# A change to a kernel

A Trainium2 kernel in Tile for eight cores. Each change is traced through the code before it is run; then its result is given, and at the end why.

## The inputs

From the reference program:

~~~python
D_MODEL = 2048
BATCH = 1
SEQ = 256
DEPTH = 1
HEAD_DIM = 128
MIX_WIDTH = D_MODEL
NSA_HEADS = MIX_WIDTH // 2 // HEAD_DIM
NSA_KV_GROUPS = 2
NSA_HPG = NSA_HEADS // NSA_KV_GROUPS
MOBA_HEADS = MIX_WIDTH // 2 // HEAD_DIM
CMP_LEN = 32
CMP_STRIDE = 16
CMP_HIDDEN = HEAD_DIM
SEL_LEN = 64
SEL_TOPK = 16
WINDOW = 512
MOBA_BLOCK = 256
MOBA_TOPK = 3
D_FF = 4 * D_MODEL
ROPE_THETA = 10000.0
EPS = 1e-6
NSA_Q_CHUNK = 64
MOBA_Q_CHUNK = 16
NSA_Q_W = NSA_HEADS * HEAD_DIM
NSA_KV_W = NSA_KV_GROUPS * HEAD_DIM
NSA_GATE_W = 3 * NSA_HEADS
MOBA_W = MOBA_HEADS * HEAD_DIM
IN_WIDTHS = (NSA_Q_W,) + (NSA_KV_W,) * 6 + (NSA_GATE_W, MOBA_W, MOBA_W, MOBA_W)
IN_COLS = sum(IN_WIDTHS)
kernel_name = 'hymba_nsa_moba_sandwich_adaln_block'
_drawn_inputs = setup_float32
def setup_float32(seed: int = 0) -> dict:
    key = jax.random.key(0)
    ks = jax.random.split(key, 18)
    nrm = lambda k, shape, s: jax.random.normal(k, shape, jnp.float32) * s
    L = DEPTH
    return {
        'x': nrm(ks[0], (BATCH, SEQ, D_MODEL), 1.0),
        'c': nrm(ks[1], (BATCH, D_MODEL), 1.0),
        'w_ada': nrm(ks[2], (L, D_MODEL, 6 * D_MODEL), 0.5 * D_MODEL ** -0.5),
        'b_ada': nrm(ks[3], (L, 6 * D_MODEL), 0.01),
        'pre_norm_mix': 1.0 + nrm(ks[4], (L, D_MODEL), 0.05),
        'post_norm_mix': 1.0 + nrm(ks[5], (L, D_MODEL), 0.05),
        'w_in': nrm(ks[6], (L, D_MODEL, IN_COLS), D_MODEL ** -0.5),
        'cmp_k_pos': nrm(ks[7], (L, CMP_LEN, HEAD_DIM), 0.1),
        'cmp_k_w1': nrm(ks[8], (L, CMP_LEN * HEAD_DIM, CMP_HIDDEN), (CMP_LEN * HEAD_DIM) ** -0.5),
        'cmp_k_w2': nrm(ks[9], (L, CMP_HIDDEN, HEAD_DIM), CMP_HIDDEN ** -0.5),
        'cmp_v_pos': nrm(ks[10], (L, CMP_LEN, HEAD_DIM), 0.1),
        'cmp_v_w1': nrm(ks[11], (L, CMP_LEN * HEAD_DIM, CMP_HIDDEN), (CMP_LEN * HEAD_DIM) ** -0.5),
        'cmp_v_w2': nrm(ks[12], (L, CMP_HIDDEN, HEAD_DIM), CMP_HIDDEN ** -0.5),
        'w_o': nrm(ks[13], (L, MIX_WIDTH, D_MODEL), MIX_WIDTH ** -0.5),
        'pre_norm_ffn': 1.0 + nrm(ks[14], (L, D_MODEL), 0.05),
        'post_norm_ffn': 1.0 + nrm(ks[15], (L, D_MODEL), 0.05),
        'w_up': nrm(ks[16], (L, D_MODEL, D_FF), D_MODEL ** -0.5),
        'w_down': nrm(ks[17], (L, D_FF, D_MODEL), D_FF ** -0.5),
    }
def setup_float32(seed=0):
    import zlib
    import numpy as np
    out = dict(_drawn_inputs(seed))
    spreads = {}
    factors = {'b_ada': 3.394,
     'pre_norm_mix': 4.004,
     'post_norm_mix': 3.463,
     'cmp_k_pos': 8.0,
     'cmp_v_pos': 9.184,
     'pre_norm_ffn': 3.57,
     'post_norm_ffn': 3.918}
    for name, (base, spread) in spreads.items():
        noise = np.random.default_rng([zlib.crc32(name.encode()), seed]).standard_normal(out[name].shape)
        drawn = base * np.exp(spread * noise) if base else spread * noise
        out[name] = __import__('jax').numpy.asarray(drawn.astype(out[name].dtype))
    for name, factor in factors.items():
        out[name] = (out[name] * factor).astype(out[name].dtype)
    return out
def setup_inputs():
    return {k: jnp.asarray(v).astype(jnp.bfloat16) for k, v in setup_float32(0).items()}
~~~

## The kernel

This version passes the check below.

~~~python
import math
import ml_dtypes
import numpy as np
import concourse.bass as bass
from concourse import mybir
from concourse.libnrt import (
    TRN2_NUM_CORES_PER_NODE as NODE,
    PhysicalAddress,
    get_dma_mask_from_physical,
    logical_to_physical_core_id,
)
from concourse.kernels.custom_comms.operand import DstId, remote_transfer
BF = mybir.dt.bfloat16
F32 = mybir.dt.float32
AF = mybir.ActivationFunctionType
ALU = mybir.AluOpType
AX = mybir.AxisListType
ENG = mybir.EngineType
D = 2048
T = 256
DH = 128
EPS = 1e-6
NEG = -1e30
INV_RT_D = 1.0 / math.sqrt(D)
KV0, QM0, VM0 = 1024, 2584, 4632
def input_shard_spec():
    ax = ("core_a", "core_b", "hbm")
    return {"w_up": (None, None, ax), "w_down": (None, ax, None)}
def _routes(logical, node4, dsts, per):
    src = logical_to_physical_core_id(logical, node4, trn_type="TRN2")
    base = logical - logical % 8
    cand = [(d, logical_to_physical_core_id(base + d, node4, trn_type="TRN2")) for d in dsts]
    taken, out = 0, []
    for d, dst in sorted(cand, key=lambda c: get_dma_mask_from_physical(src, c[1]).bit_count()):
        free = get_dma_mask_from_physical(src, dst) & ~taken
        mine = [e for e in range(16) if free >> e & 1][:per]
        assert len(mine) == per
        mask = sum(1 << e for e in mine)
        taken |= mask
        pa = PhysicalAddress.from_phys(dst)
        out.append((d, DstId(rid=pa.rid, pnc=pa.pnc), mask))
    return out
def _tables():
    pos = np.arange(T, dtype=np.float32)
    inv = (10000.0 ** (-np.arange(0, DH, 2, dtype=np.float32) / DH)).astype(np.float32)
    ang = inv[:, None] * pos[None, :]
    cos = np.concatenate([np.cos(ang), np.cos(ang)], 0)
    sin = np.concatenate([-np.sin(ang), np.sin(ang)], 0)
    sc = DH ** -0.5
    rope = np.concatenate([cos, sin], 1).astype(np.float32)
    role = np.zeros((8, 128, 6), np.float32)
    role[0::2] = [1, 0, sc, 0, 0, 1]
    role[1::2] = [0, 1, 1, 0, sc, 0]
    role[6, :, 0:2] = [0, 1]
    p = np.arange(128)
    ident = np.eye(128)
    mask = np.where(p[None, :] <= p[:, None], 0.0, NEG)
    cm = np.zeros((128, 2, 16))
    for qt in range(2):
        for i in range(16):
            cm[:, qt, i] = np.where((16 * i + 31 <= qt * 128 + p) & (i < 15), 0.0, NEG)
    tok = p[:, None] % 16 == np.arange(16)[None, :]
    cb = np.concatenate([ident, mask, cm.reshape(128, 32), tok], 1).astype(ml_dtypes.bfloat16)
    bones = (p[:, None] // 8 == p[None, :] // 8).astype(np.float32)
    return rope, role, cb, bones
def kernel(tc, ins, outs):
    nc = tc.nc
    out = outs[0]
    rope_d, role_d, cb_d, bones_d = (
        nc.inline_tensor(a, name=n) for n, a in zip(["rope_tab", "role_tab", "cb_tab", "bones_tab"], _tables()))
    G = [list(range(8))]
    dep = mybir.DependencyInfo(mybir.DependencyClass.Sync, mybir.DependencyReason.DATA)
    chain = []
    window = [3]
    held = []
    def load(dst, src, small=False):
        h = nc.sync.dma_start(out=dst, in_=src)
        if small:
            return h
        if len(chain) >= window[0]:
            tc.add_manual_dep(h.ins, chain[-window[0]].ins.name, dep, reason="load window")
        while held:
            tc.add_manual_dep(h.ins, held.pop().ins.name, dep, reason="an exchange goes first")
        chain.append(h)
        return h
    with (
        tc.sbuf_pool(name="w", bufs=1) as wp,
        tc.sbuf_pool(name="a", bufs=1) as ap,
        tc.sbuf_pool(name="tmp", bufs=2) as tp,
        tc.sbuf_pool(name="w8", bufs=12) as w8,
        tc.psum_pool(name="pm", bufs=3) as pm,
        tc.psum_pool(name="pss", bufs=3) as ps_s,
        tc.psum_pool(name="pst", bufs=2) as ps_t,
    ):
        modall = ap.tile([128, 8, 4], F32, name="modall")
        modall2 = ap.tile([128, 8, 2], F32, name="modall2")
        modall4 = ap.tile([128, 8, 4], F32, name="modall4")
        modall3 = ap.tile([128, 8, 2], F32, name="modall3")
        kvr = ap.tile([128, 7, 272], BF, name="kvr")
        qkr = ap.tile([128, 4, 256], BF, name="qkr")
        call = ap.tile([128, 8, 32], F32, name="call")
        orx = [[ap.tile([128, 1024], BF, name=f"orx{h}{q}") for q in range(2)] for h in range(2)]
        hrx = [ap.tile([128, 8, 16, 16], BF, name=f"hrx{h}") for h in range(2)]
        drx = [[ap.tile([128, n], BF, name=f"drx{h}{q}") for q, n in enumerate(w_)]
               for h, w_ in enumerate([[1024, 1024], [1024, 512, 512]])]
        frx = [ap.tile([128, 8, 256], BF, name=f"frx{h}") for h in range(2)]
        shared = [modall, modall2, modall3, modall4, kvr, qkr, call, *orx[0], *orx[1], *hrx, *drx[0], *drx[1], *frx]
        nc.scalar.preload_act_table_set("natural_log_exp_and_others")
        for h in range(2):
            nc.gpsimd.memset(frx[h][:], 0.0)
        pid = nc.sync.partition_id()
        par = pid & 1
        pair = (pid >> 1) & 3
        quad = pid & 3
        def vload(dst, n, key):
            nc.sync.dma_start(out=dst[16 * n:16 * n + 16, :], in_=ins[key][0].rearrange("(k f) -> k f", k=16))
        vec1 = wp.tile([36, 128], BF, name="vec1")
        vec2 = wp.tile([56, 128], BF, name="vec2")
        x = w8.tile([128, 2, D], BF, name="w8")
        load(x[:, 0], ins["x"][0, 0:128, :])
        vload(vec1, 0, "c")
        vload(vec1, 1, "pre_norm_mix")
        def bload(dst, row, j):
            nc.sync.dma_start(out=dst[row:row + 2, :],
                              in_=ins["b_ada"][0, bass.ds(pid * 256 + 2048 * j, 256)].rearrange("(i f) -> i f", i=2))
        for j in range(2):
            bload(vec1, 32 + 2 * j, j)
        cb = wp.tile([128, 304], BF, name="cb")
        nc.sync.dma_start(out=cb[:], in_=cb_d[:, :])
        load(x[:, 1], ins["x"][0, 128:256, :])
        ident = cb[:, 0:128]
        cmask = cb[:, 128:256]
        kmask = cb[:, 256:288].rearrange("p (q i) -> p q i", q=2)
        sel = wp.tile([128, 8, 128], BF, name="sel")
        nc.gpsimd.memset(sel[:], 0.0)
        for c in range(8):
            nc.gpsimd.tensor_copy(sel[:, c].rearrange("p (t e) -> p t e", e=8)[:, :, c], cb[:, 288:304])
        wada = {}
        def load_ada(j, cuts=(0, 8, 16)):
            if cuts[0] == 0:
                wada[j] = w8.tile([128, 16, 256], BF, name="w8")
            v = ins["w_ada"][0, :, bass.ds(pid * 256 + 2048 * j, 256)].rearrange("(k p) c -> p k c", p=128)
            for a_, b_ in zip(cuts, cuts[1:]):
                load(wada[j][:, a_:b_], v[:, a_:b_])
        load_ada(0)
        load_ada(1, (0, 8, 13, 16))
        wc = {}
        offs = [pid * 256 + KV0, par * 1024 + pair * 256 + QM0, ((pid + 1) & 1) * VM0 + pair * 256]
        def load_in(s, q):
            if q == 0:
                wc[s] = w8.tile([128, 16, 256], BF, name="w8")
            v = ins["w_in"][0, :, bass.ds(offs[s], 256)].rearrange("(k p) c -> p k c", p=128)
            load(wc[s][:, 8 * q:8 * q + 8], v[:, 8 * q:8 * q + 8])
        xsT = [w8.tile([128, 8, T], F32, name="w8") for _ in range(2)]
        hT = w8.tile([128, 16, T], BF, name="w8")
        load_in(0, 0)
        wu, wd = [], []
        wuv = ins["w_up"][0].rearrange("(k p) c -> p k c", p=128)
        wdv = ins["w_down"][0].rearrange("(k p) c -> p k c", p=128)
        def load_up(n):
            m, q = divmod(n, 2)
            if q == 0:
                wu.append(w8.tile([128, 16, 256], BF, name="w8"))
            load(wu[m][:, 8 * q:8 * q + 8], wuv[:, 8 * q:8 * q + 8, 256 * m:256 * m + 256])
        def load_down():
            n = len(wd)
            w = w8.tile([128, 8, 512], BF, name="w8")
            wd.append(w)
            for q in range(2):
                load(w[:, 4 * q:4 * q + 4], wdv[:, 4 * q:4 * q + 4, 512 * n:512 * n + 512])
        with (
            tc.collective(replica_groups=G, shared_outs=[t[:] for t in shared], sems=26) as cc,
            tc.manual_schedule(engines={ENG.PE, ENG.SP}),
        ):
            sems = iter(cc.sems)
            eps = ap.tile([128, 1], F32, name="eps")
            one = ap.tile([1, 1], BF, name="one")
            ones = ap.tile([128, 128], F32, name="ones")
            csrc = ap.tile([128, 2, 16], F32, name="csrc")
            with tc.manual_schedule(engines={ENG.DVE}):
                nc.vector.memset(eps[:], EPS)
                vpid = nc.vector.partition_id()
                vq = vpid & 3
                vg = ((vpid >> 2) & 1) * 4
                nc.vector.memset(one[:], 1.0)
                nc.vector.memset(ones[:], 1.0)
                nc.vector.memset(csrc[:], 0.0)
            def inv_sqrt(dst, src):
                lg = tp.tile([128, 1], F32, name="lg")
                nc.scalar.activation(lg[:], src, AF.Ln, bias=eps[:])
                nc.scalar.activation(dst, lg[:], AF.Exp, scale=-0.5)
            def gather(dst, src):
                sem = next(sems)
                inc = cc.remote_dma_broadcast_einops(dst, src, remote_sem=sem, repeat="R p f -> S p R f")
                cc.wait_inc(sem, inc, acquire=[dst])
            def alltoall(dst, src):
                sem = next(sems)
                inc = cc.remote_dma_broadcast_einops(dst, src, remote_sem=sem, rearrange="R (S t) f -> S (R t) f",
                                                     sizes={"t": 16})
                cc.wait_inc(sem, inc, acquire=[dst])
            ss = ap.tile([128, 2], F32, name="ss")
            rstd = ap.tile([128, 2], F32, name="rstd")
            diag = ap.tile([128, 2, 128], F32, name="diag")
            rstdB = ap.tile([128, 2, 128], F32, name="rstdB")
            for q in range(2):
                sqx = tp.tile([128, D], BF, name="osrc")
                nc.scalar.activation(sqx[:], x[:, q], AF.Square, scale=INV_RT_D, accum_out=ss[:, q:q + 1])
                inv_sqrt(rstd[:, q:q + 1], ss[:, q:q + 1])
                nc.vector.tensor_scalar(diag[:, q], ident, rstd[:, q:q + 1], None, op0=ALU.mult)
            pv = ps_t.tile([128, 36], BF, name="pt")
            nc.tensor.transpose(pv[:], vec1[:], ident[0:36, 0:36])
            px = {}
            for q in range(2):
                for g in range(2):
                    px[q, g] = (ps_s.tile([128, 8, 128], BF, name="sc") if q and g else pm.tile([128, 8, 128], BF, name="mm"))
                    for k in range(8):
                        nc.tensor.transpose(px[q, g][:, k], x[:, q, 1024 * g + 128 * k:1024 * g + 128 * k + 128], ident)
            vt = ap.tile([128, 36], F32, name="vt")
            nc.vector.tensor_copy(vt[:], pv[:])
            pre_m = vt[:, 16:32]
            ec = ap.tile([128, 16], F32, name="ec")
            nc.scalar.activation(ec[:], vt[:, 0:16], AF.Exp, scale=-1.0)
            nc.vector.tensor_scalar(ec[:], ec[:], 1.0, None, op0=ALU.add)
            nc.vector.reciprocal(ec[:], ec[:])
            sil = ap.tile([128, 16], BF, name="sil")
            nc.vector.tensor_mul(sil[:], ec[:], vt[:, 0:16])
            for q in range(2):
                pb_ = ps_t.tile([128, 128], F32, name="pt")
                nc.tensor.matmul(pb_[:], lhsT=ones[:], rhs=diag[:, q], start=True, stop=True)
                nc.scalar.copy(rstdB[:, q], pb_[:])
                for g in range(2):
                    nc.vector.tensor_mul(xsT[g][:, :, 128 * q:128 * q + 128], px[q, g][:],
                                         rstdB[:, q].unsqueeze(1).broadcast_to([128, 8, 128]))
            def warm(src, widths):
                scratch = pm.tile([128, 512], F32, name="mm")
                for w_ in widths:
                    nc.tensor.matmul(scratch[:, 0:w_], lhsT=ident, rhs=src[:].rearrange("p a b -> p (a b)")[:, 0:w_],
                                     start=True, stop=True)
            def ada(j, wide=44, ks=range(16)):
                pa = ps_t.tile([128, 2, wide], F32, name="pt")
                for i in range(2):
                    for k in ks:
                        blocks(pa[:, i], j, i, [k], ks[0], ks[-1])
                return pa[:, :, 0]
            def blocks(dst, j, i, ks, first=0, last=15):
                for k in ks:
                    nc.tensor.matmul(dst, lhsT=wada[j][:, k, 128 * i:128 * i + 128],
                                     rhs=sil[:, k:k + 1].broadcast_to([128, dst.shape[1]]),
                                     start=(k == first), stop=(k == last))
            ms1 = ap.tile([128, 4], F32, name="ms1")
            pa0 = ps_t.tile([128, 3, 32], F32, name="pt")
            pa1 = ps_t.tile([128, 32], F32, name="pt")
            for i in range(2):
                blocks(pa0[:, i], 0, i, range(16))
            for ks in [range(8), range(8, 13), range(13, 16)]:
                blocks(pa0[:, 2], 1, 0, ks)
                blocks(pa1[:], 1, 1, ks)
            nc.vector.tensor_add(ms1[:, 3:4], pa1[:, 0:1], vt[:, 35:36])
            held.append(nc.vector.tensor_add(ms1[:, 0:3], pa0[:, :, 0], vt[:, 32:35]))
            gather(modall[:], ms1[:])
            warm(x, [512] * 4)
            load_in(0, 1)
            rope = wp.tile([128, 512], F32, name="rope")
            load(rope[:], rope_d[:, :])
            role = wp.tile([128, 6], F32, name="role")
            load(role[:], role_d[bass.ds(pid, 1), :, :].rearrange("o p c -> p (o c)"), small=True)
            cpos = wp.tile([16, 128], BF, name="cpos")
            for s, n in enumerate("kv"):
                load(cpos[8 * s:8 * s + 8, :], ins[f"cmp_{n}_pos"][0, bass.ds(quad * 8, 8), :], small=True)
            load_in(2, 0)
            load_in(2, 1)
            load_in(1, 0)
            load_in(1, 1)
            am = ap.tile([128, 8, 2], F32, name="am")
            nc.vector.scalar_tensor_tensor(am[:], modall[:, :, 2:4], 1.0, pre_m.rearrange("p (r i) -> p r i", i=2),
                                           op0=ALU.add, op1=ALU.mult)
            for k in range(16):
                a_, b_ = am[:, k // 2, k % 2:k % 2 + 1], modall[:, k // 2, k % 2:k % 2 + 1]
                if k % 3 == 1:
                    nc.scalar.activation(hT[:, k], xsT[k // 8][:, k % 8], AF.Identity, scale=a_, bias=b_)
                else:
                    nc.vector.tensor_scalar(hT[:, k], xsT[k // 8][:, k % 8], a_, b_, op0=ALU.mult, op1=ALU.add)
            rtab = []
            for s in range(3):
                rt = wp.tile([128, 2, 256], F32, name=f"rtab{s}")
                nc.gpsimd.tensor_scalar(rt[:, 0], rope[:, 0:256], role[:, 2 * s:2 * s + 1], role[:, 2 * s + 1:2 * s + 2],
                                        op0=ALU.mult, op1=ALU.add)
                nc.gpsimd.tensor_scalar(rt[:, 1], rope[:, 256:512], role[:, 2 * s:2 * s + 1], None, op0=ALU.mult)
                rtab.append(rt)
            ys = {}
            def project(s, between=None):
                y = ap.tile([128, 2, 256], BF, name=f"prj{s}")
                ys[s] = y
                pcs = [pm.tile([128, 256], F32, name="mm") for _ in range(2)]
                steps = [(i, k) for i in range(2) for k in range(16)]
                if s == 0:
                    steps.sort(key=lambda step: step[1])
                for n, (i, k) in enumerate(steps):
                    nc.tensor.matmul(pcs[i][:], lhsT=wc[s][:, k, 128 * i:128 * i + 128], rhs=hT[:, k],
                                     start=(k == 0), stop=(k == 15))
                    if k < 15:
                        continue
                    pc = pcs[i]
                    half = tp.tile([128, 256], F32, name="half")
                    nc.scalar.copy(half[0:64], pc[64:128])
                    nc.scalar.copy(half[64:128], pc[0:64])
                    t1 = tp.tile([128, 256], F32, name="t1")
                    nc.vector.tensor_mul(t1[:], pc[:], rtab[s][:, 0])
                    nc.vector.tensor_mul(half[:], half[:], rtab[s][:, 1])
                    done = nc.vector.tensor_add(y[:, i], t1[:], half[:])
                    if between and i == 0:
                        between()
                return done
            sent = []
            def settle(r):
                if sent:
                    slot, counts, src = sent[0]
                    if counts[r]:
                        cc.wait_inc(slot, counts[r], acquire_for_writing=[src], block_collective=True)
            def arms():
                for arm in tc.SwitchCoreId([ENG.Pool], n=4 * NODE):
                    r = arm.logical % 8
                    settle(r)
                    yield arm, r
            def send(s):
                y = ys[s]
                sem, mine = next(sems), next(sems)
                for arm, r in arms():
                    if s == 0:
                        if r < 7:
                            cc.remote_dma_fused([
                                remote_transfer(dst_ids=[did], dma_engine_mask=m, remote_sem=sem.sem,
                                                src=y[:, d // 4 if r < 6 else 0], dst=kvr[:, r, 0:256])
                                for d, did, m in _routes(arm.logical, arm.node_id_4 & 1, list(range(8)), 2)], local_sem=mine)
                    else:
                        slot = (r & 1) + 2 * (s - 1)
                        cc.remote_dma_fused([
                            remote_transfer(dst_ids=[did], dma_engine_mask=m, remote_sem=sem.sem,
                                            src=y[:, d & 1], dst=qkr[:, slot])
                            for d, did, m in _routes(arm.logical, arm.node_id_4 & 1, [r & 6, r | 1], 8)], local_sem=mine)
                sent[:] = [(mine, [16 if s or r < 7 else 0 for r in range(8)], y[:])]
                cc.wait_inc(sem, 14 if s == 0 else 16, acquire=[kvr[:] if s == 0 else qkr[:, 2 * s - 2:2 * s]],
                            expected_ns=2000)
            held.append(project(0))
            send(0)
            cw1 = wp.tile([128, 2, 8, 128], BF, name="cw1")
            cw2 = wp.tile([128, 2, 128], BF, name="cw2")
            for s, n in enumerate("kv"):
                load(cw2[:, s], ins[f"cmp_{n}_w2"][0], small=True)
                load(cw1[:, s], ins[f"cmp_{n}_w1"][0, bass.ds(quad * 1024, 1024), :].rearrange("(l p) c -> p l c", p=128))
            V = [ap.tile([128, 2, 128], BF, name=f"V{b}") for b in range(3)]
            def values(b, srcv):
                pvt = ps_t.tile([128, 2, 128], BF, name="pt")
                for q in range(2):
                    nc.tensor.transpose(pvt[:, q], srcv[:, 128 * q:128 * q + 128], ident)
                nc.scalar.copy(V[b][:], pvt[:])
            qn, qm = qkr[:, 3], qkr[:, 0]
            keys = [kvr[:, 2], kvr[:, 4], qkr[:, 1]]
            kc = ap.tile([128, 16], BF, name="kc")
            vc = ap.tile([16, 128], BF, name="vc")
            nm = [ap.tile([128, 4], F32, name=f"nm{h}") for h in range(2)]
            sm = [ap.tile([128, 4], F32, name=f"sm{h}") for h in range(2)]
            nm3 = ap.tile([128, 2], F32, name="nm3")
            sm3 = ap.tile([128, 2], F32, name="sm3")
            place, P, PT = {}, {}, {}
            for h in range(2):
                for b in range(4):
                    P[h, b] = ap.tile([128, 128 * (h + 1) if b < 3 else 16], BF, name=f"P{h}{b}")
                    PT[h, b] = ap.tile([128, h + 1, 128], BF, name=f"PT{h}{b}")
            def score(h, b, where):
                w = 128 * (h + 1)
                qs = slice(128 * h, 128 * h + 128)
                place[h, b] = where
                if b < 3:
                    nc.tensor.matmul(where, lhsT=(qm if b == 2 else qn)[:, qs], rhs=keys[b][:, 0:w], start=True, stop=False)
                    nc.tensor.matmul(where[:, w - 128:w], lhsT=ident, rhs=cmask, start=False, stop=True)
                else:
                    nc.tensor.matmul(where, lhsT=qn[:, qs], rhs=kc[:], start=True, stop=False)
                    nc.tensor.matmul(where, lhsT=ident, rhs=kmask[:, h], start=False, stop=True)
            def lows(dst, src):
                nc.vector.tensor_reduce(dst, src, AX.X, ALU.max, negate=True)
            def power(h, b):
                if b < 3:
                    n_, s_ = nm[h][:, b:b + 1], sm[h][:, b:b + 1]
                else:
                    n_, s_ = nm3[:, h:h + 1], sm3[:, h:h + 1]
                nc.scalar.activation(P[h, b][:], place[h, b], AF.Exp, bias=n_, accum_out=s_)
            def weigh(h, b):
                p_ = P[h, b][:]
                if b == 2:
                    nc.vector.tensor_scalar(p_, p_, sm[h][:, 2:3], None, op0=ALU.mult)
                elif b == 3:
                    nc.vector.tensor_scalar(p_, p_, sm3[:, h:h + 1], gt[:, h, 0:1], op0=ALU.mult, op1=ALU.mult)
                else:
                    nc.vector.tensor_scalar(p_, p_, sm[h][:, b:b + 1], gt[:, h, b + 1:b + 2], op0=ALU.mult, op1=ALU.mult)
            def flip(h, b):
                pT = ps_t.tile([128, h + 1, 128], BF, name="pt")
                if b == 3:
                    nc.tensor.transpose(pT[0:16, 0], P[h, b][:], ident)
                    nc.vector.tensor_copy(PT[h, b][0:16, 0], pT[0:16, 0])
                    return
                for k in range(h + 1):
                    nc.tensor.transpose(pT[:, k], P[h, b][:, 128 * k:128 * k + 128], ident)
                if b in (0, 2):
                    nc.scalar.copy(PT[h, b][:], pT[:])
                else:
                    nc.vector.tensor_copy(PT[h, b][:], pT[:])
            def mix(h):
                pn = ps_t.tile([128, 2, 128], F32, name="pt")
                for k in range(h + 1):
                    nc.tensor.matmul(pn[:, 1], lhsT=V[2][:, k], rhs=PT[h, 2][:, k], start=(k == 0), stop=(k == h))
                for b in range(2):
                    for k in range(h + 1):
                        nc.tensor.matmul(pn[:, 0], lhsT=V[b][:, k], rhs=PT[h, b][:, k], start=(b == 0 and k == 0), stop=False)
                nc.tensor.matmul(pn[:, 0], lhsT=vc[:], rhs=PT[h, 3][0:16, 0], start=False, stop=True)
                oT = ap.tile([128, 2, 128], BF, name=f"oT{h}")
                nc.scalar.copy(oT[:], pn[:])
                return oT
            waiting = []
            def out_proj(h, oT, osrc, n, later=False, by=None):
                pw = pm.tile([128, 512], F32, name="mm")
                for s in range(2):
                    nc.tensor.matmul(pw[:], lhsT=oT[:, s], rhs=wo[:, s, 512 * n:512 * n + 512],
                                     start=(s == 0), stop=(s == 1))
                def evacuate():
                    if n % 2:
                        done = nc.scalar.copy(osrc[:, 512 * n:512 * n + 512], pw[:])
                        alltoall(orx[h][n // 2][:], osrc[:, 1024 * (n // 2):1024 * (n // 2) + 1024])
                    elif by is not None:
                        done = by.copy(osrc[:, 512 * n:512 * n + 512], pw[:])
                    else:
                        done = nc.vector.tensor_copy(osrc[:, 512 * n:512 * n + 512], pw[:])
                    return done
                if later:
                    waiting.append(evacuate)
                else:
                    return evacuate()
            wo = w8.tile([128, 2, D], BF, name="w8")
            def load_wo(s, q=None):
                cols = slice(0, D) if q is None else slice(1024 * q, 1024 * q + 1024)
                load(wo[:, s, cols], ins["w_o"][0, bass.ds(pid * 128 + 1024 * s, 128), cols])
            ms2 = ap.tile([128, 2], F32, name="ms2")
            ms4 = ap.tile([128, 4], F32, name="ms4")
            vt2 = ap.tile([128, 56], F32, name="vt2")
            post_m, pre_f, post_f = (vt2[:, 16 * n:16 * n + 16].rearrange("p (r i) -> p r i", i=2) for n in range(3))
            def rows(va, vb, name):
                wide = ap.tile([128, 2, 16, 8], BF, name=name + "w")
                for i in range(2):
                    nc.vector.tensor_mul(wide[:, i], va[:, :, i].unsqueeze(1).broadcast_to([128, 16, 8]),
                                         vb[:, :, i].unsqueeze(1).broadcast_to([128, 16, 8]))
                yield
                pr_ = ps_t.tile([128, 2, 128], BF, name="pt")
                for i in range(2):
                    nc.tensor.transpose(pr_[:, i], wide[:, i].rearrange("p t c -> p (t c)"), ident)
                r_ = ap.tile([128, 256], F32, name=name)
                nc.scalar.copy(r_[:], pr_[:].rearrange("p i f -> p (i f)"))
                yield r_
            def fold(parts, pf=None, only=None):
                if pf is None:
                    pf = ps_s.tile([128, 256], F32, name="sc")
                cols = [p_[:, 256 * c:256 * c + 256] for p_ in parts for c in range(p_.shape[1] // 256)]
                for c in only or range(8):
                    nc.tensor.matmul(pf[:], lhsT=sel[:, c], rhs=cols[c], start=(c == 0), stop=(c == 7))
                return pf
            def sumsq(src, name):
                jk = tp.tile([128, 256], F32, name="jk")
                sq = ap.tile([128, 1], F32, name=name)
                nc.scalar.activation(jk[:], src, AF.Square, scale=INV_RT_D, accum_out=sq[:])
                return sq
            def across(sq, name):
                pq = ps_t.tile([128, 1], F32, name="pt")
                nc.tensor.matmul(pq[:], lhsT=bones[:], rhs=sq[:], start=True, stop=True)
                rs = ap.tile([128, 1], F32, name=name)
                inv_sqrt(rs[:], pq[:])
                return rs
            af = ap.tile([128, 8, 2], F32, name="af")
            x2 = [ap.tile([128, 256], F32, name=f"x2{h}") for h in range(2)]
            st = [ap.tile([128, 4], F32, name=f"st{h}") for h in range(2)]
            pfs = {}
            def own_square(h):
                jk = tp.tile([128, 256], F32, name="jk")
                nc.scalar.activation(jk[:], xown[:, h], AF.Square, scale=INV_RT_D, accum_out=st[h][:, 3:4])
            def post(h):
                fold(orx[h], pfs[h], range(4, 8))
                pf = pfs[h]
                jk = tp.tile([128, 256], F32, name="jk")
                nc.scalar.activation(jk[:], pf[:], AF.Square, scale=INV_RT_D, accum_out=st[h][:, 0:1])
                yield
                u = tp.tile([128, 256], F32, name="pn")
                nc.vector.tensor_mul(u[:], pf[:], gpm[:])
                jk2 = tp.tile([128, 256], F32, name="jk2")
                nc.vector.tensor_tensor_reduce(jk2[:], u[:], xown[:, h], 2.0 / D, 0.0, ALU.mult, ALU.add, st[h][:, 1:2])
                jk = tp.tile([128, 256], F32, name="jk")
                nc.scalar.activation(jk[:], u[:], AF.Square, scale=INV_RT_D, accum_out=st[h][:, 2:3])
                pq = pm.tile([128, 4], F32, name="mm")
                nc.tensor.matmul(pq[:], lhsT=bones[:], rhs=st[h][:], start=True, stop=True)
                yield
                r1 = ap.tile([128, 1], F32, name=f"r1{h}")
                st2 = {h: ap.tile([128, 2], F32, name=f"sq{h}")}
                lg = tp.tile([128, 1], F32, name="lg")
                nc.scalar.activation(lg[:], pq[:, 0:1], AF.Ln, bias=eps[:])
                nc.scalar.copy(st2[h][:], pq[:, 1::2])
                nc.scalar.activation(r1[:], lg[:], AF.Exp, scale=-0.5)
                m = ap.tile([128, 2], F32, name=f"m{h}")
                nc.scalar.activation(m[:, 0:1], pq[:, 2:3], AF.Identity, scale=r1[:], bias=st2[h][:, 0:1])
                nc.scalar.activation(m[:, 1:2], m[:, 0:1], AF.Relu, scale=r1[:], bias=st2[h][:, 1:2])
                r2 = ap.tile([128, 1], F32, name=f"r2{h}")
                inv_sqrt(r2[:], m[:, 1:2])
                nc.vector.scalar_tensor_tensor(x2[h][:], u[:], r1[:], xown[:, h], op0=ALU.mult, op1=ALU.add)
                yield
                ub = tp.tile([128, 256], BF, name="u")
                nc.vector.tensor_scalar(ub[:], x2[h][:], r2[:], None, op0=ALU.mult)
                yield
                pu = ps_t.tile([128, 2, 16, 8], BF, name="pt")
                for i in range(2):
                    nc.tensor.transpose(pu[:, i].rearrange("p t c -> p (t c)"), ub[:, 128 * i:128 * i + 128], ident)
                v1 = tp.tile([128, 8, 2, 16], F32, name="v1")
                hsrc = ap.tile([128, 8, 2, 16], BF, name=f"hsrc{h}")
                nc.vector.tensor_mul(v1[:], pu[:].rearrange("p i t c -> p c i t"),
                                     af[:].unsqueeze(3).broadcast_to([128, 8, 2, 16]))
                done = nc.vector.tensor_add(hsrc[:], v1[:], modall4[:, :, 0:2].unsqueeze(3).broadcast_to([128, 8, 2, 16]))
                gather(hrx[h][:].rearrange("p r k t -> p r (k t)"), hsrc[:].rearrange("p c i t -> p (c i t)"))
                yield done
            def busy(n):
                warm(hT, [512] * n)
            fT = [ap.tile([128, 8, 128], BF, name=f"fT{h}") for h in range(2)]
            pus = {}
            sent1 = []
            def up(h, m, between={}, wait=False):
                if m % 4 == 0:
                    pus[h, m // 4] = pm.tile([128, 4, 128], F32, name="mm")
                pu = pus[h, m // 4]
                for k in range(16):
                    for stage in between.get(k, ()):
                        sent1[:] = [next(stage)]
                    nc.tensor.matmul(pu[:, m % 4].rearrange("p (r t) -> p r t", r=8),
                                     lhsT=wu[m // 2][:, k, 128 * (m % 2):128 * (m % 2) + 128], rhs=hrx[h][:, :, k],
                                     start=(k == 0), stop=(k == 15))
                if m % 4 == 3 and not wait:
                    square(h, m)
            def square(h, m):
                rl = tp.tile([128, 4, 128], F32, name="rl")
                nc.scalar.activation(rl[:], pus[h, m // 4][:], AF.Relu)
                nc.vector.tensor_mul(fT[h][:, m - 3:m + 1], rl[:], rl[:])
            hands = tc.manual_schedule(engines={ENG.DVE, ENG.Activation})
            with hands:
                held.append(project(2))
                send(2)
                mine3 = ap.tile([128, 3], BF, name="mine3")
                nc.vector.tensor_copy(mine3[:], ident[:, bass.ds(vpid * 3, 3)])
                load_wo(0, 0)
                load_wo(0, 1)
                for n, key in enumerate(["post_norm_mix", "pre_norm_ffn", "post_norm_ffn"]):
                    vload(vec2, n, key)
                for j in range(2, 6):
                    bload(vec2, 44 + 2 * j, j)
                bones = wp.tile([128, 128], F32, name="bones")
                load(bones[:], bones_d[:, :], small=True)
                xown = wp.tile([128, 2, 256], BF, name="xown")
                for h in range(2):
                    load(xown[:, h], ins["x"][0, bass.ds(pid * 16 + 128 * h, 16), :].rearrange("t (c f) -> (t c) f", c=8),
                         small=True)
                pp = pm.tile([128, 16], BF, name="mm")
                nc.tensor.transpose(pp[:], cpos[:], ident[0:16, 0:16])
                posT = ap.tile([128, 2, 8], BF, name="posT")
                nc.vector.tensor_copy(posT[:], pp[:].rearrange("p (s l) -> p s l", s=2))
                blk = ap.tile([128, 2, 8, 15], BF, name="blk")
                win = kvr[:, 0:2, bass.ds(vq * 8, 240)].rearrange("p s (i l) -> p s l i", l=16)[:, :, 0:8, :]
                nc.vector.tensor_add(blk[:], win, posT[:].unsqueeze(3).broadcast_to([128, 2, 8, 15]))
                yq = project(1)
                pk = pm.tile([128, 2, 16], F32, name="mm")
                for s in range(2):
                    for l in range(8):
                        nc.tensor.matmul(pk[:, s, 0:15], lhsT=cw1[:, s, l], rhs=blk[:, s, l], start=(l == 0), stop=(l == 7))
                held.append(nc.scalar.copy(csrc[:, :, 0:15], pk[:, :, 0:15]))
                gather(call[:], csrc[:].rearrange("p s i -> p (s i)"))
                send(1)
                load_wo(1, 0)
                s0 = ps_s.tile([128, 288], F32, name="sc")
                s1 = ps_s.tile([128, 2, 256], F32, name="sc")
                s2 = ps_s.tile([128, 384], F32, name="sc")
                values(0, kvr[:, 3])
                values(1, kvr[:, 5])
                for b in range(2):
                    score(0, b, s0[:, 128 * b:128 * b + 128])
                pg = pm.tile([128, 2, 4], F32, name="mm")
                for q in range(2):
                    nc.tensor.matmul(pg[:, q, 0:3], lhsT=kvr[:, 6, 128 * q:128 * q + 128], rhs=mine3[:],
                                     start=True, stop=True)
                for b in range(2):
                    score(1, b, s1[:, b])
                busy(5)
                gt = ap.tile([128, 2, 4], F32, name="gt")
                hid = ap.tile([128, 32], F32, name="hid")
                eh = ap.tile([128, 32], F32, name="eh")
                hb = ap.tile([128, 2, 16], BF, name="hb")
                lows(nm[0][:, 0:2], s0[:, 0:256].rearrange("p (b k) -> p b k", b=2))
                power(0, 0)
                nc.scalar.activation(gt[:, :, 0:3], pg[:, :, 0:3], AF.Exp, scale=-1.0)
                nc.vector.tensor_reduce(hid[:], call[:, bass.ds(vg, 4), :].rearrange("p r f -> p f r"), AX.X, ALU.add)
                nc.scalar.activation(eh[:], hid[:], AF.Exp, scale=-1.0)
                held.append(yq)
                load_wo(1, 1)
                load_ada(2)
                load_ada(3)
                load_ada(4, (0, 4))
                power(0, 1)
                lows(nm[1][:, 0:2], s1[:])
                nc.vector.tensor_scalar(eh[:], eh[:], 1.0, None, op0=ALU.add)
                nc.vector.reciprocal(eh[:], eh[:])
                nc.vector.tensor_mul(hb[:].rearrange("p s i -> p (s i)"), eh[:], hid[:])
                nc.vector.tensor_scalar(gt[:, :, 0:3], gt[:, :, 0:3], 1.0, None, op0=ALU.add)
                nc.vector.reciprocal(gt[:, :, 0:3], gt[:, :, 0:3])
                power(1, 0)
                pcv = pm.tile([128, 256], F32, name="mm")
                nc.tensor.matmul(pcv[:, 0:16], lhsT=cw2[:, 0], rhs=hb[:, 0], start=True, stop=True)
                nc.tensor.matmul(pcv[0:16, 128:256], lhsT=hb[:, 1], rhs=cw2[:, 1], start=True, stop=True)
                nc.vector.reciprocal(sm[0][:, 0:2], sm[0][:, 0:2])
                weigh(0, 0)
                nc.vector.tensor_copy(kc[:], pcv[:, 0:16])
                weigh(0, 1)
                nc.scalar.copy(vc[:], pcv[0:16, 128:256])
                power(1, 1)
                score(0, 2, s2[:, 0:128])
                score(1, 2, s2[:, 128:384])
                for h in range(2):
                    score(h, 3, s0[:, 256 + 16 * h:272 + 16 * h])
                flip(0, 0)
                flip(0, 1)
                lows(nm[0][:, 2:3], place[0, 2])
                power(0, 2)
                lows(nm3[:], s0[:, 256:288].rearrange("p (h i) -> p h i", h=2))
                nc.vector.tensor_scalar(nm3[:], nm3[:], 1e20, None, op0=ALU.min)
                power(0, 3)
                power(1, 3)
                pv2 = pm.tile([128, 56], BF, name="mm")
                nc.tensor.transpose(pv2[:], vec2[:], ident[0:56, 0:56])
                nc.vector.tensor_copy(vt2[:], pv2[:])
                values(2, qkr[:, 2])
                busy(4)
                nc.vector.reciprocal(sm[0][:, 2:3], sm[0][:, 2:3])
                weigh(0, 2)
                flip(0, 2)
                busy(1)
                def norm3(h):
                    nc.vector.tensor_scalar(sm3[:, h:h + 1], sm3[:, h:h + 1], 1e-30, None, op0=ALU.max)
                    nc.vector.reciprocal(sm3[:, h:h + 1], sm3[:, h:h + 1])
                    weigh(h, 3)
                norm3(0)
                nc.vector.reciprocal(sm[1][:, 0:2], sm[1][:, 0:2])
                weigh(1, 0)
                flip(0, 3)
                oT0 = mix(0)
                weigh(1, 1)
                lows(nm[1][:, 2:3], place[1, 2])
                flip(1, 0)
                osrc = [tp.tile([128, D], BF, name="osrc") for _ in range(2)]
                out_proj(0, oT0, osrc[0], 0)
                out_proj(0, oT0, osrc[0], 1)
                power(1, 2)
                norm3(1)
                flip(1, 1)
                out_proj(0, oT0, osrc[0], 2)
                nc.vector.reciprocal(sm[1][:, 2:3], sm[1][:, 2:3])
                weigh(1, 2)
                flip(1, 3)
                held.append(out_proj(0, oT0, osrc[0], 3))
                ms4h = ap.tile([128, 2], F32, name="ms4h")
                load_ada(4, (4, 8, 16))
                nc.vector.tensor_add(ms2[:], ada(2), vt2[:, 48:50])
                load_up(0)
                load_up(1)
                gather(modall2[:], ms2[:])
                flip(1, 2)
                for h in range(2):
                    pfs[h] = ps_s.tile([128, 256], F32, name="sc")
                fold(orx[0], pfs[0], range(4))
                oT1 = mix(1)
                own_square(0)
                gpms = rows(modall2, post_m, "gpm")
                next(gpms)
                p0, p1 = post(0), post(1)
                next(p0)
                gpm = next(gpms)
                pa3 = ada(3)
                pa4 = ada(4, ks=range(8))
                next(p0)
                own_square(1)
                nc.vector.tensor_add(ms4[:, 0:2], pa3, vt2[:, 50:52])
                nc.vector.tensor_add(ms4h[:], pa4, vt2[:, 52:54])
                held.append(nc.vector.tensor_add(ms4[:, 2:4], ms4h[:], ada(4, ks=range(8, 16))))
                gather(modall4[:], ms4[:])
                load_up(2)
                next(p0)
                next(p0)
                out_proj(1, oT1, osrc[1], 0, by=nc.scalar)
                out_proj(1, oT1, osrc[1], 1)
                out_proj(1, oT1, osrc[1], 2, later=True)
                nc.vector.scalar_tensor_tensor(af[:], modall4[:, :, 2:4], 1.0, pre_f, op0=ALU.add, op1=ALU.mult)
                next(p0)
                waiting.pop()()
                held.append(out_proj(1, oT1, osrc[1], 3))
                for n in range(3, 8):
                    load_up(n)
                busy(4)
                fold(orx[1], pfs[1], range(4))
                up(0, 0)
                next(p1)
                up(0, 1)
                up(0, 2, {8: [p1]})
                next(p1)
                next(p1)
                up(0, 3, wait=True)
                up(0, 4, {12: [p1]})
                square(0, 3)
                up(0, 5)
            held.append(sent1[0])
            for _ in range(4):
                load_down()
            for h, m in [(0, 6), (0, 7), (1, 0), (1, 1), (1, 2), (1, 3), (1, 4), (1, 5), (1, 6), (1, 7)]:
                up(h, m)
            load_ada(5)
            dsrc = [tp.tile([128, D], BF, name="osrc") for h in range(2)]
            def down(h, n, between=()):
                pd = pm.tile([128, 512], F32, name="mm")
                for m in range(8):
                    if m == 4:
                        for stage in between:
                            next(stage)
                    nc.tensor.matmul(pd[:], lhsT=fT[h][:, m], rhs=wd[n][:, m], start=(m == 0), stop=(m == 7))
                to = dsrc[h][:, 512 * n:512 * n + 512]
                if n == 3:
                    nc.vector.tensor_copy(to[:, 0:256], pd[:, 0:256])
                    done = nc.scalar.copy(to[:, 256:512], pd[:, 256:512])
                else:
                    done = nc.scalar.copy(to, pd[:]) if n % 2 else nc.vector.tensor_copy(to, pd[:])
                if h == 1 and n >= 2:
                    alltoall(drx[h][n - 1][:], to)
                elif n % 2:
                    alltoall(drx[h][n // 2][:], dsrc[h][:, 512 * n - 512:512 * n + 512])
                return done
            def final(h):
                pf = fold(drx[h])
                sq = sumsq(pf[:], f"sd{h}")
                yield
                r3 = across(sq, f"r3{h}")
                yield
                t_ = tp.tile([128, 256], F32, name="pn")
                nc.vector.tensor_mul(t_[:], pf[:], gpf[:])
                fsrc = ap.tile([128, 256], BF, name=f"fsrc{h}")
                nc.vector.scalar_tensor_tensor(fsrc[:], t_[:], r3[:], x2[h][:], op0=ALU.mult, op1=ALU.add)
                yield
                sem = next(sems)
                mine = next(sems)
                for arm, r in arms():
                    cc.remote_dma_fused([
                        remote_transfer(dst_ids=[did], dma_engine_mask=m, remote_sem=sem.sem,
                                        src=fsrc[:], dst=frx[h][:, r])
                        for d, did, m in _routes(arm.logical, arm.node_id_4 & 1, [0], 8)], local_sem=mine)
                    if r == 0:
                        cc.wait_inc(sem, 64, acquire=[frx[h][:]], expected_ns=2000)
                    if h == 1:
                        cc.wait_inc(mine, 8, acquire_for_writing=[fsrc[:]], block_collective=True)
                sent[:] = [(mine, [8] * 8, fsrc[:])]
                nc.sync.dma_start(
                    out=out[0, 128 * h:128 * h + 128, :].rearrange("(r t) (c f) -> (t c) r f", r=8, c=8),
                    in_=frx[h][:])
                yield
            ms3 = ap.tile([128, 2], F32, name="ms3")
            f0, f1 = final(0), final(1)
            with tc.manual_schedule(engines={ENG.DVE, ENG.Activation}):
                for n in range(4):
                    down(0, n)
                nc.vector.tensor_add(ms3[:], ada(5), vt2[:, 54:56])
                gather(modall3[:], ms3[:])
                gpfs = rows(modall3, post_f, "gpf")
                down(1, 0)
                next(gpfs)
                next(f0)
                gpf = next(gpfs)
                down(1, 1, [f0, f0, f0])
                down(1, 2)
                down(1, 3)
                next(f1)
                next(f1)
                next(f1)
                next(f1)
~~~

## The check

Each version is built for the chip and then run in the instruction-level simulator with its race detector on. The run must end, and the outputs must be finite and agree with the reference within bounds. A version can fail by a data race, a semaphore race, a deadlock, NaN or inf, wrong values, a read of memory that it has not written, or a refusal by the build. The simulator fills memory that was never written with NaN and refuses most reads of bytes that still belong to an earlier tile. Tile gives a tile its slot at its first write; tiles of one tag take their slots in the order in which the code first writes them, while other ready work may be reordered; a deadlock over slots is found when the kernel is built.

## Change 1, to the kernel above

~~~diff
--- before.py
+++ after.py
@@ -114,17 +114,12 @@
         quad = pid & 3
         def vload(dst, n, key):
             nc.sync.dma_start(out=dst[16 * n:16 * n + 16, :], in_=ins[key][0].rearrange("(k f) -> k f", k=16))
-        vec1 = wp.tile([36, 128], BF, name="vec1")
-        vec2 = wp.tile([56, 128], BF, name="vec2")
+        vec1 = wp.tile([32, 128], BF, name="vec1")
+        vec2 = wp.tile([48, 128], BF, name="vec2")
         x = w8.tile([128, 2, D], BF, name="w8")
         load(x[:, 0], ins["x"][0, 0:128, :])
         vload(vec1, 0, "c")
         vload(vec1, 1, "pre_norm_mix")
-        def bload(dst, row, j):
-            nc.sync.dma_start(out=dst[row:row + 2, :],
-                              in_=ins["b_ada"][0, bass.ds(pid * 256 + 2048 * j, 256)].rearrange("(i f) -> i f", i=2))
-        for j in range(2):
-            bload(vec1, 32 + 2 * j, j)
         cb = wp.tile([128, 304], BF, name="cb")
         nc.sync.dma_start(out=cb[:], in_=cb_d[:, :])
         load(x[:, 1], ins["x"][0, 128:256, :])
@@ -135,6 +130,8 @@
         nc.gpsimd.memset(sel[:], 0.0)
         for c in range(8):
             nc.gpsimd.tensor_copy(sel[:, c].rearrange("p (t e) -> p t e", e=8)[:, :, c], cb[:, 288:304])
+        brow = wp.tile([6, 256], BF, name="brow")
+        nc.sync.dma_start(out=brow[:], in_=ins["b_ada"][0].rearrange("(j c) -> j c", j=6)[:, bass.ds(pid * 256, 256)])
         wada = {}
         def load_ada(j, cuts=(0, 8, 16)):
             if cuts[0] == 0:
@@ -207,15 +204,15 @@
                 nc.scalar.activation(sqx[:], x[:, q], AF.Square, scale=INV_RT_D, accum_out=ss[:, q:q + 1])
                 inv_sqrt(rstd[:, q:q + 1], ss[:, q:q + 1])
                 nc.vector.tensor_scalar(diag[:, q], ident, rstd[:, q:q + 1], None, op0=ALU.mult)
-            pv = ps_t.tile([128, 36], BF, name="pt")
-            nc.tensor.transpose(pv[:], vec1[:], ident[0:36, 0:36])
+            pv = ps_t.tile([128, 32], BF, name="pt")
+            nc.tensor.transpose(pv[:], vec1[:], ident[0:32, 0:32])
             px = {}
             for q in range(2):
                 for g in range(2):
                     px[q, g] = (ps_s.tile([128, 8, 128], BF, name="sc") if q and g else pm.tile([128, 8, 128], BF, name="mm"))
                     for k in range(8):
                         nc.tensor.transpose(px[q, g][:, k], x[:, q, 1024 * g + 128 * k:1024 * g + 128 * k + 128], ident)
-            vt = ap.tile([128, 36], F32, name="vt")
+            vt = ap.tile([128, 32], F32, name="vt")
             nc.vector.tensor_copy(vt[:], pv[:])
             pre_m = vt[:, 16:32]
             ec = ap.tile([128, 16], F32, name="ec")
@@ -250,13 +247,18 @@
             ms1 = ap.tile([128, 4], F32, name="ms1")
             pa0 = ps_t.tile([128, 3, 32], F32, name="pt")
             pa1 = ps_t.tile([128, 32], F32, name="pt")
+            pbr = pm.tile([128, 2, 6], BF, name="mm")
+            for i in range(2):
+                nc.tensor.transpose(pbr[:, i], brow[:, 128 * i:128 * i + 128], ident[0:6, 0:6])
+            bias = ap.tile([128, 12], F32, name="bias")
+            nc.vector.tensor_copy(bias[:].rearrange("p (j i) -> p i j", i=2), pbr[:])
             for i in range(2):
                 blocks(pa0[:, i], 0, i, range(16))
             for ks in [range(8), range(8, 13), range(13, 16)]:
                 blocks(pa0[:, 2], 1, 0, ks)
                 blocks(pa1[:], 1, 1, ks)
-            nc.vector.tensor_add(ms1[:, 3:4], pa1[:, 0:1], vt[:, 35:36])
-            held.append(nc.vector.tensor_add(ms1[:, 0:3], pa0[:, :, 0], vt[:, 32:35]))
+            nc.vector.tensor_add(ms1[:, 3:4], pa1[:, 0:1], bias[:, 3:4])
+            held.append(nc.vector.tensor_add(ms1[:, 0:3], pa0[:, :, 0], bias[:, 0:3]))
             gather(modall[:], ms1[:])
             warm(x, [512] * 4)
             load_in(0, 1)
@@ -441,7 +443,7 @@
                 load(wo[:, s, cols], ins["w_o"][0, bass.ds(pid * 128 + 1024 * s, 128), cols])
             ms2 = ap.tile([128, 2], F32, name="ms2")
             ms4 = ap.tile([128, 4], F32, name="ms4")
-            vt2 = ap.tile([128, 56], F32, name="vt2")
+            vt2 = ap.tile([128, 48], F32, name="vt2")
             post_m, pre_f, post_f = (vt2[:, 16 * n:16 * n + 16].rearrange("p (r i) -> p r i", i=2) for n in range(3))
             def rows(va, vb, name):
                 wide = ap.tile([128, 2, 16, 8], BF, name=name + "w")
@@ -552,8 +554,6 @@
                 load_wo(0, 1)
                 for n, key in enumerate(["post_norm_mix", "pre_norm_ffn", "post_norm_ffn"]):
                     vload(vec2, n, key)
-                for j in range(2, 6):
-                    bload(vec2, 44 + 2 * j, j)
                 bones = wp.tile([128, 128], F32, name="bones")
                 load(bones[:], bones_d[:, :], small=True)
                 xown = wp.tile([128, 2, 256], BF, name="xown")
@@ -633,8 +633,8 @@
                 nc.vector.tensor_scalar(nm3[:], nm3[:], 1e20, None, op0=ALU.min)
                 power(0, 3)
                 power(1, 3)
-                pv2 = pm.tile([128, 56], BF, name="mm")
-                nc.tensor.transpose(pv2[:], vec2[:], ident[0:56, 0:56])
+                pv2 = pm.tile([128, 48], BF, name="mm")
+                nc.tensor.transpose(pv2[:], vec2[:], ident[0:48, 0:48])
                 nc.vector.tensor_copy(vt2[:], pv2[:])
                 values(2, qkr[:, 2])
                 busy(4)
@@ -667,7 +667,7 @@
                 held.append(out_proj(0, oT0, osrc[0], 3))
                 ms4h = ap.tile([128, 2], F32, name="ms4h")
                 load_ada(4, (4, 8, 16))
-                nc.vector.tensor_add(ms2[:], ada(2), vt2[:, 48:50])
+                nc.vector.tensor_add(ms2[:], ada(2), bias[:, 4:6])
                 load_up(0)
                 load_up(1)
                 gather(modall2[:], ms2[:])
@@ -686,8 +686,8 @@
                 pa4 = ada(4, ks=range(8))
                 next(p0)
                 own_square(1)
-                nc.vector.tensor_add(ms4[:, 0:2], pa3, vt2[:, 50:52])
-                nc.vector.tensor_add(ms4h[:], pa4, vt2[:, 52:54])
+                nc.vector.tensor_add(ms4[:, 0:2], pa3, bias[:, 6:8])
+                nc.vector.tensor_add(ms4h[:], pa4, bias[:, 8:10])
                 held.append(nc.vector.tensor_add(ms4[:, 2:4], ms4h[:], ada(4, ks=range(8, 16))))
                 gather(modall4[:], ms4[:])
                 load_up(2)
@@ -771,7 +771,7 @@
             with tc.manual_schedule(engines={ENG.DVE, ENG.Activation}):
                 for n in range(4):
                     down(0, n)
-                nc.vector.tensor_add(ms3[:], ada(5), vt2[:, 54:56])
+                nc.vector.tensor_add(ms3[:], ada(5), bias[:, 10:12])
                 gather(modall3[:], ms3[:])
                 gpfs = rows(modall3, post_f, "gpf")
                 down(1, 0)
~~~

### Trace

1. The hunks in order.
 - `vec1` shrinks from 36 to 32 partitions and `vec2` from 56 to 48 (pool `w`). `bload` and its two calls into `vec1` go.
 - `brow`, `[6, 256]` BF in pool `w`, is added with one DMA on `nc.sync`.
 - `pv` becomes `[128, 32]`, its identity `ident[0:32, 0:32]`, and `vt` `[128, 32]`.
 - `pbr`, `[128, 2, 6]` BF in `pm` under tag `mm`, gets two PE transposes. `bias`, `[128, 12]` F32, gets one DVE copy. The two `ms1` adds now read `bias`.
 - `vt2` becomes `[128, 48]`.
 - The four `bload` calls into `vec2` go.
 - `pv2` becomes `[128, 48]`, with identity `ident[0:48, 0:48]`.
 - `ms2`, `ms4`, `ms4h` and `ms3` read `bias` columns 4:6, 6:8, 8:10 and 10:12.
 No semaphore is touched by hand.

2. Are all rows of the smaller vectors written? `vload(vec1, 0, "c")` and `vload(vec1, 1, "pre_norm_mix")` write rows 0:16 and 16:32, which is all 32. The loop over three keys writes `vec2` rows 0:16, 16:32 and 32:48, which is all 48. The transposes read exactly those rows. Readers of `vt` use 0:16 (silu) and `pre_m` 16:32. Readers of `vt2` use `16 * n:16 * n + 16` for n = 0..2, ending at 48. Every former use of `vt` 32:36 or `vt2` 48:56 is replaced in the diff: two in `ms1`, then `ms2`, `ms4`, `ms4h`, `ms3`. No stale index remains.

3. Does the new DMA fetch the same bytes? `ins["b_ada"][0].rearrange("(j c) -> j c", j=6)` gives `[6, 2048]`, because 6 * 2048 = 12288. The slice `bass.ds(pid * 256, 256)` gives row j the elements 2048*j + 256*pid onward, 256 of them. The removed `bload` read `pid * 256 + 2048 * j` for 256, split into i = 0, 1 of 128 each. For pid 0, j 0 that is 0:256; for pid 3, j 2 it is 4864:5120; for pid 7, j 5 it is 12032:12288, the end of the vector. Within a row the bound is 7*256 + 256 = 2048, exact. `load_ada(5)` already needs the same limit on `pid`. Destination shape `[6, 256]` matches, both sides are BF so there is no cast, and partitions come from dim 0 with a contiguous last dim.

4. Are the transposes legal? `brow[:, 128 * i:128 * i + 128]` is `[6, 128]`; with `ident[0:6, 0:6]` the result is `[128, 6]`, the shape of `pbr[:, i]`. Both operands start at partition 0. The Trainium skill's PSUM page says that a 2-byte transpose writes pairs as 4-byte words, and lands correctly when each run has unit step, even length and a 4-byte start. `pbr[:, 0]` starts at byte 0 and `pbr[:, 1]` at 6 * 2 = 12; both have length 6. The condition holds, and the second transpose does not touch the first one's bytes 0:12. It clears the bank's written-bits, but nothing accumulates in that bank while `pbr` holds it. This suspicion closes on the numbers 0, 12 and 6.

5. Is the index order of `bias` right? The copy writes `bias[:].rearrange("p (j i) -> p i j", i=2)` from `pbr`, so column 2*j + i receives element (i, j). Partition p then holds b_ada[2048*j + 256*pid + 128*i + p].
 - First: `bias[:, 0:3]` is (j0,i0), (j0,i1), (j1,i0), the same as old `vt` rows 32, 33, 34, and `pa0[:, 0]`, `pa0[:, 1]`, `pa0[:, 2]` hold those in that order.
 - `bias[:, 3:4]` is (j1,i1), old row 35, against `pa1`.
 - Old `vt2` row 44 + 2*j: j = 2 is 48, now 4; j = 3 is 50, now 6; j = 4 is 52, now 8; j = 5 is 54, now 10. All agree.
 The output view is `[128, 2, 6]` with steps 1 and 2 in SBUF, 4-byte elements, and the source is a BF read of PSUM by VectorE, which is permitted at element alignment.

6. Can the extra `mm` tile deadlock? `pm` has three slots. First writes in order under `mm`: `px[0,0]`, `px[0,1]`, `px[1,0]`, then `pbr`, `warm`'s scratch, and `project(0)`'s two `pcs`. `px[1,1]` is in `sc`. `pbr` needs one of the first three released. `px[0,0]` is released after `nc.vector.tensor_mul(xsT[0]...)` for q = 0, which needs `rstdB[:, 0]`, copied by ScalarE from `pb_`. The `pb_` matmuls for q = 0 and q = 1 precede the `pbr` transposes on PE, whose order is fixed by the manual schedule. `pb_` is in `ps_t`: slots go `pv`, `pb_` q0, then `pb_` q1 once `pv` is copied to `vt`, which depends on no later PE work. So PE waits for `pbr`'s slot only on DVE and ScalarE work whose inputs are earlier.
 Next, scratch needs another release: `px[0,1]`, by the same kind of multiply. `pcs[0]` may need `px[1,0]`, freed by the q = 1 multiply, and `pcs[1]` may need `pbr`, freed by the `bias` copy, whose input is already complete. No cycle. Later `mm` tiles keep their order relative to each other, and `pbr` is not held past its one copy.

7. Does `held` or the SP order make a cycle? `held.append` of the `ms1` add makes the next windowed load, `load_in(0, 1)`, wait for that add. The add needs `pa0` and `bias`, hence `brow`. The `brow` DMA is issued with `nc.sync.dma_start` outside `load`, before `load_ada(0)` and outside the manual block, so it takes no window place and no held edge. It waits on no later load. Closed by `nc.sync.dma_start(out=brow[:]` standing ahead of `wada = {}`.

8. Are there races or unordered reads? `brow`, `pbr` and `bias` are ordinary tiles, so Tile inserts the waits from DMA to PE, PE to DVE and DVE copy to DVE adds. PSUM tiles occupy separate banks, so the DVE copy of `pbr` does not share a bank with the `blocks` matmuls into `pa0` and `pa1`. Each add has one PSUM input and one SBUF input, within VectorE's limit. `ms3`'s late read at `bias[:, 10:12]` is still in a single-buffer pool under a unique name, so nothing reuses the slot. Removed `bload` DMAs carried no explicit waits.

9. Does space hold? Pool by pool, bytes per partition before the change: `w8` is 12 * 8192 = 98304. `tmp` is 2 * (4096 + 4 + 1024*6 + 512 + 2048) = 25608. `w` is 256 + 256 + 608 + 2048 + 2048 + 24 + 256 + 6144 + 4096 + 512 + 512 + 1024 = 17784. Pool `a` is 40032 for the shared tiles plus about 27000 for the rest. The sum is near 208700 of about 212992, so about 4200 remain before padding. The change adds 512 + 48 and removes 16 + 32, net 512. Rounding the some fifty small tiles to 32 bytes costs roughly 1 to 1.5 KiB. The total fits with a margin of about 2 KiB, though pool `a` was partly rounded in the sum.

10. Weighing: the values, shapes and orders agree. The riskiest new access is `pbr` in a full `mm` ring; it closes because `nc.tensor.matmul(pb_[:], lhsT=ones[:], rhs=diag[:, q]` precedes it on PE. The remaining doubt is the space margin of step 9. The forecast is a pass.

Verdict before the run: it passes the check (chance of passing: 92 in 100).

### Result

The version passed the check.

## Why change 1 passed

A near version read memory that it had not written, or went out of bounds:

~~~text
concourse.bass_interp.WorkerFailure: Worker process crashed during simulation: 1 (exit code 1), 2 (exit code 1), 3 (exit code 1), 4 (exit code 1), 5 (exit code 1), 6 (exit code 1), 7 (exit code 1), 8 (exit code 1)
Worker 1 raised ValueError: brow_159: access pattern [[256, 6], [1, 256]] at element offset 0, with 2-byte elements, spans bytes [0, 512) of each partition, counted from the tensor's first byte there, but the tensor's bytes there are [0, 256). On trn2 a run past the end does not wrap into the next partition: it lands on whatever is allocated after the tensor in the same one. Keep the access inside the tensor, or allocate one tensor that covers the whole range
[cut]
~~~

From that version to this one:

~~~diff
--- before.py
+++ after.py
@@ -131,8 +131,6 @@
         for c in range(8):
             nc.gpsimd.tensor_copy(sel[:, c].rearrange("p (t e) -> p t e", e=8)[:, :, c], cb[:, 288:304])
-        brow = wp.tile([12, 128], BF, name="brow")
-        nc.sync.dma_start(out=brow[:].rearrange("(j i) f -> j i f", i=2),
-                          in_=ins["b_ada"][0].rearrange("(j c) -> j c", j=6)[:, bass.ds(pid * 256, 256)]
-                          .rearrange("j (i f) -> j i f", i=2))
+        brow = wp.tile([6, 256], BF, name="brow")
+        nc.sync.dma_start(out=brow[:], in_=ins["b_ada"][0].rearrange("(j c) -> j c", j=6)[:, bass.ds(pid * 256, 256)])
         wada = {}
         def load_ada(j, cuts=(0, 8, 16)):
@@ -250,8 +248,9 @@
             pa0 = ps_t.tile([128, 3, 32], F32, name="pt")
             pa1 = ps_t.tile([128, 32], F32, name="pt")
-            pbr = pm.tile([128, 12], BF, name="mm")
-            nc.tensor.transpose(pbr[:], brow[:], ident[0:12, 0:12])
+            pbr = pm.tile([128, 2, 6], BF, name="mm")
+            for i in range(2):
+                nc.tensor.transpose(pbr[:, i], brow[:, 128 * i:128 * i + 128], ident[0:6, 0:6])
             bias = ap.tile([128, 12], F32, name="bias")
-            nc.vector.tensor_copy(bias[:], pbr[:])
+            nc.vector.tensor_copy(bias[:].rearrange("p (j i) -> p i j", i=2), pbr[:])
             for i in range(2):
                 blocks(pa0[:, i], 0, i, range(16))
~~~

The place most easily broken is the SBUF side of the new bias load. This version gives `brow` the shape `[6, 256]`: partition j holds the 256 elements of chunk j from `pid * 256`, and the DMA writes `brow[:]` with dim 0 stepping one partition and dim 1 running 256 elements, 512 bytes, inside the row.

The near version declared `brow` as `[12, 128]`, a 256-byte row, and wrote it through `brow[:].rearrange("(j i) f -> j i f", i=2)`. There i steps one whole row. The message prints the destination as `[[256, 6], [1, 256]]`: i and f have merged into one 256-element run that spans bytes `[0, 512)` of a partition whose tensor has `[0, 256)`. The Trainium skill's SBUF and DMA pages say that partitions come from dim 0 alone; they and the message say that a run past the row's end does not wrap into the next partition.

Splitting i therefore moves to the PE: `brow[:, 128 * i:128 * i + 128]` slices the free dimension, and the copy through `bias[:].rearrange("p (j i) -> p i j", i=2)` puts element (i, j) in column 2j + i, the order the adds read. That view splits the free dimension only, so it stays inside each partition.

On a chip. No chip run of this version is shown, and a pass in the simulator leaves that open.

The trace in hindsight. The forecast was right. Step 3 decided it: "Destination shape `[6, 256]` matches" and "partitions come from dim 0 with a contiguous last dim" is the rule that the near version broke; steps 4 and 5 close the transposes and the column order.

The pool sums of step 9 hold. Tags `half`, `t1`, `jk`, `pn`, `jk2` and `v1` make six of 1024, `u` 512, `rl` 2048, `osrc` 4096, `lg` 4: 12804, doubled 25608. The pool `a` figure "about 27000" was an estimate, and adding its tiles gives 27028. Step 9 is false in its padding: about 34 tiles, not some fifty, are not multiples of 32 bytes, and rounding them costs about 780 bytes, not 1 to 1.5 KiB. It is also false that pool `a` was partly rounded, since its terms are raw sizes. The first error lies on the safe side, and the run settles the doubt: the build found space.

To carry over. When several small DMAs into an SBUF tile are merged into one, check that the tile side steps partitions in dim 0 only and that each later run fits inside the tile's row.
